# A change to a kernel

A Trainium2 kernel in raw Bass for eight cores. Each change is traced through the code before it is run; then its result is given, and at the end why.

## The inputs

From the reference program:

~~~python
D_MODEL = 1024
BATCH = 8
SEQ = 2048
DEPTH = 1
GLA_HEADS = 4
GLA_DK = 64
GLA_DV = 128
GLA_GATE_RANK = 16
GLA_GATE_NORMALIZER = 16.0
GLA_CHUNK = 64
MLA_HEADS = 8
MLA_NOPE = 64
MLA_ROPE = 32
MLA_QK = MLA_NOPE + MLA_ROPE
MLA_V = 64
MLA_Q_RANK = 256
MLA_KV_RANK = 128
ROPE_BASE = 10000.0
Q_BLOCK = 128
GLA_WIDTH = GLA_HEADS * GLA_DV
MLA_WIDTH = MLA_HEADS * MLA_V
MIX_WIDTH = GLA_WIDTH + MLA_WIDTH
IN_SPLITS = (GLA_HEADS * GLA_DK, GLA_HEADS * GLA_DK, GLA_WIDTH, GLA_WIDTH,
             GLA_GATE_RANK, GLA_GATE_RANK, MLA_Q_RANK, MLA_KV_RANK, MLA_ROPE)
IN_WIDTH = sum(IN_SPLITS)
N_GROUPS = 4
EXPERTS_PER_GROUP = 8
TOP_K_IN_GROUP = 2
D_EXPERT = 256
EPS = 1e-6
kernel_name = 'hybrid_gla_mla_hmoe_encoder_block'
def setup_inputs(seed: int = 0) -> dict:
    key = jax.random.key(seed)
    ks = jax.random.split(key, 24)
    L = DEPTH
    f32 = jnp.float32
    def nrm(k, shape, fan_in):
        return jax.random.normal(k, shape, f32) * fan_in ** -0.5
    def gain(k, shape):
        return 1.0 + 0.05 * jax.random.normal(k, shape, f32)
    def bias(k, shape):
        return 0.01 * jax.random.normal(k, shape, f32)
    return {
        'x': jax.random.normal(ks[0], (BATCH, SEQ, D_MODEL), f32),
        'positions': jnp.broadcast_to(jnp.arange(SEQ, dtype=jnp.int32)[None, :], (BATCH, SEQ)),
        'norm1_gain': gain(ks[1], (L, D_MODEL)),
        'w_in': nrm(ks[2], (L, D_MODEL, IN_WIDTH), D_MODEL),
        'gla_gk_fwd_w': nrm(ks[3], (L, GLA_GATE_RANK, GLA_HEADS * GLA_DK), GLA_GATE_RANK),
        'gla_gk_fwd_b': bias(ks[4], (L, GLA_HEADS * GLA_DK)),
        'gla_gk_bwd_w': nrm(ks[5], (L, GLA_GATE_RANK, GLA_HEADS * GLA_DK), GLA_GATE_RANK),
        'gla_gk_bwd_b': bias(ks[6], (L, GLA_HEADS * GLA_DK)),
        'gla_out_gain': gain(ks[7], (L, GLA_DV)),
        'mla_q_gain': gain(ks[8], (L, MLA_Q_RANK)),
        'mla_w_qb': nrm(ks[9], (L, MLA_Q_RANK, MLA_HEADS * MLA_QK), MLA_Q_RANK),
        'mla_kv_gain': gain(ks[10], (L, MLA_KV_RANK)),
        'mla_w_kvb': nrm(ks[11], (L, MLA_KV_RANK, MLA_HEADS * (MLA_NOPE + MLA_V)), MLA_KV_RANK),
        'q_norm_gain': gain(ks[12], (L, MLA_QK)),
        'k_norm_gain': gain(ks[13], (L, MLA_QK)),
        'w_out': nrm(ks[14], (L, MIX_WIDTH, D_MODEL), MIX_WIDTH),
        'norm2_gain': gain(ks[15], (L, D_MODEL)),
        'w_router_group': nrm(ks[16], (L, D_MODEL, N_GROUPS), D_MODEL),
        'b_router_group': bias(ks[17], (L, N_GROUPS)),
        'w_router_expert': nrm(ks[18], (L, D_MODEL, N_GROUPS * EXPERTS_PER_GROUP), D_MODEL),
        'b_router_expert': bias(ks[19], (L, N_GROUPS * EXPERTS_PER_GROUP)),
        'w_expert_gate': nrm(ks[20], (L, N_GROUPS, EXPERTS_PER_GROUP, D_MODEL, D_EXPERT), D_MODEL),
        'w_expert_up': nrm(ks[21], (L, N_GROUPS, EXPERTS_PER_GROUP, D_MODEL, D_EXPERT), D_MODEL),
        'w_expert_down': nrm(ks[22], (L, N_GROUPS, EXPERTS_PER_GROUP, D_EXPERT, D_MODEL), D_EXPERT),
    }
~~~

## The kernel

This version passes the check below. Parts that the changes do not touch are left out, as marked.

~~~python
import contextlib
import math
import numpy as np
import ml_dtypes
import concourse.bass as bass
import concourse.mybir as mybir
from concourse.bass_utils import run_bass_kernel_spmd
F32 = mybir.dt.float32
BF16 = mybir.dt.bfloat16
I32 = mybir.dt.int32
ALU = mybir.AluOpType
AF = mybir.ActivationFunctionType
AX = mybir.AxisListType
S_LEN = 2048
D = 1024
NT = 16
EPS = 1e-6
PI = math.pi
HT = 96
CAP = 2 * HT
HROW = D
HW = HROW // 2
# ... lines 23 to 28 left out
class Op:
    __slots__ = ("eng", "fn", "deps", "signal", "sig", "dma", "dsem", "dval", "alld", "n", "seg", "idx", "nbytes", "tag", "raw")
class Sched:
    ENGS = ("pe", "act", "dve", "pool", "sp")
    def __init__(self, nc, n_dma_sems=None):
        self.nc = nc
        self.ops = {e: [] for e in self.ENGS}
        self.n_dma_sems = dict(n_dma_sems or {"pool": 64, "sp": 24, "act": 8, "dve": 8, "pe": 8})
        self.dma_count = {e: 0 for e in self.ENGS}
        self.tiles = {}
# ... lines 39 to 58 left out
    def alias(self, new_names, old_names):
        if self.stopped:
            return
        for nn in new_names:
            tn = self.t(nn)
            for on in old_names:
                to = self.t(on)
                if to.w is not None:
                    tn.r.append(to.w)
                tn.r.extend(to.r)
    def barrier(self):
# ... lines 70 to 72 left out
        for e in self.ENGS:
            for o in reversed(self.ops[e]):
                if not o.dma:
                    lasts.append(o)
                    break
        lasts.extend(self.dma_since_barrier)
        self.dma_since_barrier = []
# ... lines 80 to 86 stand in the diff
        o.raw = raw
        o.n = n
        o.nbytes = nbytes
        o.seg = self.seg
        o.idx = self.nops
        self.nops += 1
        o.eng = eng
        o.fn = fn
        o.dma = dma
        o.signal = False
        o.sig = 0
        deps = {}
        reads = self._tl(reads)
        writes = self._tl(writes)
        for t in reads:
            if t.w is not None:
                deps[id(t.w)] = (t.w, "raw")
            if t.name[0] == "P" and t.name[1:].isdigit():
                for r in t.r:
                    if id(r) not in deps and r.eng != eng:
                        deps[id(r)] = (r, "war")
        for t in writes:
            if t.w is not None and id(t.w) not in deps:
                deps[id(t.w)] = (t.w, "waw")
# ... lines 111 to 116 stand in the diff
            self.pending[eng] = []
        o.alld = [p for p, _k in deps.values()]
        reads = list(dict.fromkeys(reads))
        o.tag = ("R:" + ",".join(t.name for t in reads) + " W:" + ",".join(t.name for t in writes))
        dl = []
        for p, kind in deps.values():
# ... lines 123 to 128 left out
        o.deps = dl
# ... lines 130 to 158 left out
    def reschedule(self):
# ... lines 160 to 169 left out
        for sg in sorted(segs):
            ops = segs[sg]
# ... lines 172 to 236 left out
        self.ops = new
    def emit(self, es, final_wait_ops=()):
# ... lines 239 to 241 left out
        sems = {e: es.enter_context(nc.semaphore("s_" + e)) for e in self.ENGS}
        dsems = {e: [es.enter_context(nc.semaphore("d_%s_%d" % (e, i)))
# ... lines 244 to 259 left out
        for e in self.ENGS:
            ops = self.ops[e]
            if not ops:
                continue
            def body(engine, e=e, ops=ops):
# ... lines 265 to 275 left out
                for o in ops:
# ... lines 277 to 283 left out
                    if o.raw:
                        o.fn(engine, plain_wait)
# ... lines 286 to 299 left out
SB_BASE = 16640
SB_END = 229376
class Alloc:
# ... lines 303 to 310 left out
    def __call__(self, name, shape, dt, at=None):
# ... lines 312 to 315 left out
        if at is None:
            at = self.off
# ... lines 318 to 320 left out
def bcast_ap(ap, pattern):
    return bass.AP(ap.tensor, ap.offset, [list(ap.ap[0])] + [list(p) for p in pattern])
def build(debug=False, stop_after=None):
    nc = bass.Bass("TRN2", target_bir_lowering=False)
    dr = lambda n, s, dt=F32: nc.dram_tensor(n, list(s), dt, kind="ExternalInput")
# ... lines 326 to 329 left out
    gkf_w = dr("gla_gk_fwd_w", [16, 256])
    gkf_b = dr("gla_gk_fwd_b", [1, 256])
    gkb_w = dr("gla_gk_bwd_w", [16, 256])
    gkb_b = dr("gla_gk_bwd_b", [1, 256])
# ... lines 334 to 338 left out
    gqn_d = dr("q_norm_gain", [1, 96])
    gkn_d = dr("k_norm_gain", [1, 96])
# ... lines 341 to 346 left out
    wexp_d = dr("w_exp", [32 * 128 * 3, 2048])
# ... lines 348 to 356 left out
    wbf = nc.dram_tensor("w_bf", [32 * 128, 6144], BF16, kind="Internal")
# ... lines 358 to 363 left out
    hbuf = nc.dram_tensor("h2_rows", [32 * S_LEN + HT, HW], F32, kind="Internal")
    S = Sched(nc)
    A = Alloc(nc)
    op = S.op
    final_ops = []
    with contextlib.ExitStack() as es:
        PW = [es.enter_context(nc.psum_tensor("pb%d" % i, [128, 1024], F32)) for i in range(4)]
        PWb = [p.bitcast(BF16) for p in PW]
        P = [PW[i // 2][:, (i % 2) * 512:(i % 2) * 512 + 512] for i in range(8)]
        Pb = [PWb[i // 2][:, (i % 2) * 1024:(i % 2) * 1024 + 1024] for i in range(8)]
        PN = ["P%d" % i for i in range(8)]
# ... lines 375 to 379 left out
        def dma(q, out, in_, reads=(), writes=(), **kw):
            return op(q, lambda e: e.dma_start(out=out, in_=in_, **kw), reads=reads, writes=writes, dma=True,
                      nbytes=fsz(out) * 4 * 128)
        def act(out, in_, func, reads, writes, **kw):
            return op("act", lambda e: e.activation(out=out, in_=in_, func=func, **kw), reads=reads, writes=writes,
                      n=fsz(out))
        def rsqrt_act(out, in_, n, reads, writes):
            act(out, in_, AF.Ln, reads, writes, scale=1.0 / n, bias=EPS)
            act(out, out, AF.Exp, writes, writes, scale=-0.5)
        def tt(eng, out, in0, in1, o, reads, writes):
            return op(eng, lambda e: e.tensor_tensor(out=out, in0=in0, in1=in1, op=o), reads=reads, writes=writes,
                      n=fsz(out))
        def ts(eng, out, in0, s1, s2, o0, o1, reads, writes):
            if o1 is None:
                return op(eng, lambda e: e.tensor_scalar(out=out, in0=in0, scalar1=s1, scalar2=None, op0=o0),
                          reads=reads, writes=writes, n=fsz(out))
            return op(eng, lambda e: e.tensor_scalar(out=out, in0=in0, scalar1=s1, scalar2=s2, op0=o0, op1=o1),
                      reads=reads, writes=writes, n=fsz(out))
        def stt(out, in0, sc, in1, o0, o1, reads, writes):
            return op("dve", lambda e: e.scalar_tensor_tensor(out=out, in0=in0, scalar=sc, in1=in1, op0=o0, op1=o1),
                      reads=reads, writes=writes, n=fsz(out))
        def mm(out, lhsT, rhs, start, stop, reads, writes):
            return op("pe", lambda e: e.matmul(out, lhsT=lhsT, rhs=rhs, start=start, stop=stop),
                      reads=reads, writes=writes, n=fsz(rhs) * (4 if rhs.dtype == F32 else 1))
        def tr(out, in_, ident, reads, writes):
            return op("pe", lambda e: e.transpose(out=out, in_=in_, identity=ident), reads=reads, writes=writes, n=128)
        def cp(eng, out, in_, reads, writes):
            if eng == "act":
                return act(out, in_, AF.Copy, reads, writes)
            return op(eng, lambda e: e.tensor_copy(out=out, in_=in_), reads=reads, writes=writes, n=fsz(out))
        def memset(eng, ap, val, writes):
            return op(eng, lambda e: e.memset(ap, val), writes=writes, n=fsz(ap))
        def bcast_row(dram, n):
            return bass.AP(dram, 0, [[0, 128], [1, n]])
        K1 = 1024
        ident = A("ident", [128, 128], BF16)
        M0 = SB_BASE + 256
# ... lines 417 to 424 left out
        def region(base, end):
            st = [base]
            def al(name, shape, dt):
                esz = 2 if dt == BF16 else 4
                nb = (int(np.prod(shape[1:])) * esz + 63) // 64 * 64
                at = st[0]
# ... lines 431 to 434 left out
        mixM = A("mixM", [128, 4, S_LEN], BF16, at=M0)
        qhT = A("qhT", [128, 8, S_LEN], BF16, at=QH0)
        khT = A("khT", [128, 8, S_LEN], BF16, at=KH0)
        vA = A("vA", [128, 4, NT, 192], BF16, at=VA0)
        rp = region(WKP, SB_END)
        gout = rp("gout", [128, 1], F32)
        R = region(W0, WKP)
# ... lines 442 to 444 left out
        hT = R("hT", [128, 8, 1024], BF16)
        wm = R("w_in_mla", [128, 8, 416], BF16)
        wqb = R("wqb", [128, 2, 768], BF16)
        wkvb = R("wkvb", [128, 1024], BF16)
        wg = R("w_in_gla", [128, 8, 1568], BF16)
# ... lines 450 to 456 stand in the diff
        posi = R("posi", [128, NT], I32)
        posf = R("posf", [128, NT], F32)
        lrb = R("lrb", [64, 1], F32)
        sqj = R("sqj", [128, D], BF16)
# ... lines 461 to 463 left out
        ab = [R("ab%d" % i, [128, 384], BF16) for i in range(2)]
        abT = [R("abT%d" % i, [128, 3, 128], BF16) for i in range(2)]
        sqn = R("sqn", [128, 16, 96], BF16)
        rg = [R("rg%d" % i, [128, 16, 32], F32) for i in range(2)]
        rg2 = R("rg2", [128, 16, 48], F32)
        rb = R("rb", [128, 16, 32], F32)
        qkf = [R("qkf%d" % i, [128, 16, 96], BF16) for i in range(2)]
        MR = region(M0, QH0)
        qkst = [MR("qkst%d" % i, [128, 512], F32) for i in range(3)]
        vst = [MR("vst%d" % i, [128, 512], BF16) for i in range(2)]
# ... lines 474 to 479 stand in the diff
        ki = TR("ki", [128, NT, 16], I32)
        rr = TR("rr", [128, NT, 16], F32)
# ... lines 482 to 490 stand in the diff
        dma("sp", ident[:, :], ident_d[:, :], writes=["ident"])
        dma("sp", g1[:, :], bcast_row(g1_d, D), writes=["g1"])
        dma("sp", xt[1][:, :], x_d[128:256, :], writes=["xt1"])
        dma("act", posi[:, :], pos_d[:, :], writes=["posi"])
        dma("act", invf[:, :], invf_d[:, :], writes=["invf"])
        memset("pool", gcol[:, :], 1.0, ["gcol"])
        dma("pool", wm[:, :, :], win_d.ap()[:, 1568:1984].rearrange("(c p) n -> p c n", p=128), writes=["wm"])
        dma("pool", wqb[:, :, :], wqb_d.ap().rearrange("(c p) n -> p c n", p=128), writes=["wqb"])
        dma("pool", wkvb[:, :], wkvb_d[:, :], writes=["wkvb"])
        dma("pool", wg[:, :, :], win_d.ap()[:, 0:1568].rearrange("(c p) n -> p c n", p=128), writes=["wg"])
        memset("pool", wlr[:, :, :], 0.0, ["wlr"])
        dma("pool", wlr[:, :, 0:16], win_d.ap()[:, 1536:1552].rearrange("(c p) n -> p c n", p=128), reads=["wlr"], writes=["wlr"])
# ... lines 503 to 522 stand in the diff
            tt("dve", ang[:, :, :], bcast_ap(invf[:, 0:16], [[0, NT], [1, 16]]), pb_, ALU.mult, ["invf", "posf"], ["ang"])
            tt("dve", rr[:, :, :], bcast_ap(invf[:, 16:32], [[0, NT], [1, 16]]), pb_, ALU.mult, ["invf", "posf"], ["rr"])
            tt("dve", ang[:, :, :], ang[:, :, :], rr[:, :, :], ALU.add, ["ang", "rr"], ["ang"])
            ts("dve", kk[:, :, :], ang[:, :, :], 1.0 / (2 * PI), None, ALU.mult, None, ["ang"], ["kk"])
            cp("dve", ki[:, :, :], kk[:, :, :], ["kk"], ["ki"])
            cp("dve", kk[:, :, :], ki[:, :, :], ["ki"], ["kk"])
# ... lines 529 to 547 left out
        def hslot(t):
            return slice((t % 8) * 128, (t % 8) * 128 + 128)
        def hname(t):
            return "hT_%d" % (t // 4 % 2)
        def st_A1(t):
# ... lines 553 to 555 left out
            sI = "A%d" % i
# ... lines 557 to 567 left out
        def st_E1a(t):
            i = t % 2
            sI = "_%d" % i
# ... lines 571 to 575 left out
            rsqrt_act(stq[i][:, 2:4], stq[i][:, 0:2], 256, ["stqA" + sI], ["stqB" + sI])
            cp("act", krr[i][:, :], P[0][:, 384:416], ["P0"], ["krr" + sI])
            stt(ab[i][:, 0:256], P[0][:, 0:256], stq[i][:, 2:3], gqa[:, 0:256], ALU.mult, ALU.mult,
                ["P0", "stqB" + sI, "gqa"], ["ab" + sI])
            stt(ab[i][:, 256:384], P[0][:, 256:384], stq[i][:, 3:4], gqa[:, 256:384], ALU.mult, ALU.mult,
                ["P0", "stqB" + sI, "gqa"], ["ab" + sI])
# ... lines 582 to 591 stand in the diff
            i = t % 2
            sI = "_%d" % i
            for nb in range(2):
                for kc in range(2):
                    mm(P[2 + nb][:, 0:384], abT[i][:, kc, :], wqb[:, kc, nb * 384:(nb + 1) * 384], kc == 0, kc == 1,
                       ["abT" + sI, "wqb"], [PN[2 + nb]])
# ... lines 598 to 612 left out
            tt("dve", rg[i][:, 0:8, :].rearrange("p (b h) d -> p b h d", b=2), q_ps[:, :, :, 64:96],
               bcast_ap(rq, [[4, 2], [1, 4], [0, 32]]), ALU.mult, ["P2", "P3", "stqC" + sI], ["rg" + sI])
            rk_ = stq[i][:, 16:17]
            tt("dve", qkf[i][:, 8:16, 0:64], kv_ps[:, :, 0:64], bcast_ap(rk_, [[1, 8], [0, 64]]), ALU.mult,
               ["P4", "P5", "stqC" + sI], ["qkf" + sI])
            tt("dve", rg[i][:, 8:16, :], bcast_ap(krr[i][:, :], [[0, 8], [1, 32]]), bcast_ap(rk_, [[1, 8], [0, 32]]), ALU.mult,
               ["krr" + sI, "stqC" + sI], ["rg" + sI])
# ... lines 620 to 627 stand in the diff
            tt("pool", rb[:, :, :], rg2[:, :, 16:48], c2, ALU.mult, ["rg2", "cs"], ["rb"])
            tt("pool", qkf[i][:, :, 64:96], rg[i][:, :, :], rb[:, :, :], ALU.add, ["rg" + sI, "rb"], ["qkf" + sI])
        def st_Lt(t, half):
# ... lines 631 to 654 stand in the diff
                if kind == "q":
                    lhsT = wg[:, kc, idx * 128:(idx + 1) * 128]
                elif kind == "k":
                    lhsT = wg[:, kc, 256 + idx * 128:256 + (idx + 1) * 128]
                elif kind == "g":
                    lhsT = wg[:, kc, 1024 + idx * 128:1024 + (idx + 1) * 128]
# ... lines 661 to 684 stand in the diff
        st_A1(0)
        st_A1(1)
        rope_tables()
        for step in range(NT + 5):
            def has(k):
                return 0 <= step - k < NT
# ... lines 691 to 706 left out
            if bq:
                b2_block(*bq.pop(0))
            if has(3):
                st_Lt(step - 3, 1)
            if has(2):
                st_Lr(step - 2)
            while bq:
# ... lines 714 to 725 stand in the diff
        R = region(WK0, WKP)
        pbuf = [R("pbuf%d" % i, [128, 2, 512], BF16) for i in range(3)]
        rcb = R("rcb", [128, 512], F32)
        dec = R("dec", [128, 4, 32], F32)
        D1A = WK0 + 8 * K1 + 512
# ... lines 731 to 735 left out
        t63 = R("t63", [128, NCQ], F32)
        EbL = [R("gtE%d" % i, [128, QW], F32) for i in range(2)]
        smask = R("smask", [128, QW], BF16)
# ... lines 739 to 749 stand in the diff
            for j, kn in enumerate(("q", "k")):
                r0 = ((hp * 4 + qd) * 2 + j) * 128
                dma("sp", PVf[:, 4 * qd:4 * qd + 4, 768 + j * 128:896 + j * 128],
                    qksp[r0:r0 + 128, :].rearrange("p (t n) -> p t n", t=4),
                    reads=["qksp%s%d%d" % (kn, hp, qd)], writes=["%sw%d" % (kn, qd)])
        def lr_load(i):
# ... lines 756 to 771 stand in the diff
            hp, r_ = divmod(itd, 8)
            qd, d_ = divmod(r_, 2)
            dh = d_ * 2 + hp
            G = GL[itd % 2]
            gn, fn = "G%d" % (itd % 2), "Fc"
# ... lines 777 to 822 left out
            pv = Pb[7][:, 0:512].rearrange("p (t n) -> p t n", t=4)
            for tq in range(4):
                tr(pv[:, tq, :], kdT[:, tq * 128:(tq + 1) * 128], ident[:, :], ["kdT", "ident"], ["P7"])
            cp("dve", kd[:, 4 * qd:4 * qd + 4, dh * 128:(dh + 1) * 128], pv, ["P7"], ["kd"])
            if hp == 0 and d_ == 1:
# ... lines 828 to 851 stand in the diff
                co = (dh % 2) * 256
                mm(P[pbk][:, co:co + 256], kd[rows, t, dh * 128:(dh + 1) * 128], PVb[rows, t, 1536 + hp * 256:1792 + hp * 256],
# ... lines 854 to 861 stand in the diff
        for h in range(8):
            even = (h % 2 == 0)
            vrows = slice(0, 64) if even else slice(64, 128)
# ... lines 865 to 875 left out
            for qg in range(4):
                qsl = slice(qg * 512, (qg + 1) * 512)
                ob = 4 + (it % 2)
                for kp in range(9):
                    if kp < 8:
                        g_ = it * 8 + kp
# ... lines 882 to 886 left out
                        act(pbuf[g_ % 3][:, :, :].rearrange("p a n -> p (a n)"), PW[sw][:, :], AF.Exp, [PN[2 * sw], PN[2 * sw + 1]],
                            ["pbuf%d" % (g_ % 3)], scale=scale)
                    if kp >= 1:
                        g_ = it * 8 + kp - 1
                        for u in range(2):
                            kt = 2 * (kp - 1) + u
                            mm(P[ob][:, :], vA[:, h // 2, kt, vo:vo + 128], pbuf[g_ % 3][:, u, :], kt == 0, kt == 15,
# ... lines 894 to 900 stand in the diff
                    d2_step(2 * (it - 16))
                    d2_step(2 * (it - 16) + 1)
                it += 1
        S.alias(["wo"], ["kd"])
        dma("sp", wo[:, :, :], wobf.ap().rearrange("(c p) n -> p c n", p=128), reads=["wobf"], writes=["wo"])
        S.barrier()
# ... lines 907 to 910 left out
        HB0 = QH0 + 16 * K1
        NHB = 8
        X = PVf
        hbF = A("hb2", [128, NHB, HW], F32, at=HB0)
# ... lines 915 to 923 stand in the diff
        masks = VR("masks", [128, 256], BF16)
        lgA = VR("lgA", [128, NT, 36], F32)
        wr = VR("wr", [128, 8, 36], BF16)
        rbias = VR("rbias", [128, 36], F32)
        R = region(WK0 + 8 * K1, WKP)
# ... lines 929 to 950 left out
        posI = [posA[:, q_, :, :] for q_ in range(4)]
# ... lines 952 to 955 left out
        M1R = region(M0 + 24 * K1, HB0)
        sil = [M1R("sil%d" % b, [128, 2 * CAP], F32) for b in range(2)]
        hid = [M1R("hid%d" % b, [128, 2 * CAP], BF16) for b in range(2)]
        SLOTS = [(KH0, "A"), (M0 + 12 * K1, "B"), (M0, "B"), (KD0, "C"), (KD0 + 12 * K1, "C"), (VA0, "B")]
# ... lines 960 to 966 stand in the diff
        def load_w(i):
            e_ = ORDER[i]
            s_ = i % NRING
# ... lines 970 to 976 stand in the diff
            return op("pool", lambda e: e.indirect_dma_start(out=out, out_offset=oo, in_=in_, in_offset=io, **kw),
                      reads=reads, writes=writes, dma=True, nbytes=fsz(in_) * 2 * 128)
        dma("sp", masks[:, :], masks_d[:, :], writes=["masks"])
        memset("pool", onesf[:, :], 1.0, ["onesf"])
        dma("sp", xt2[0][:, :], x_d[0:128, :], writes=["xt2_0"])
        dma("sp", g2[:, :], bcast_row(g2_d, D), writes=["g2"])
# ... lines 983 to 989 left out
        NR0 = 32 * S_LEN
        nload = [0]
        def red(out, in_, o, reads, writes):
            return op("dve", lambda e: e.tensor_reduce(out=out, in_=in_, axis=AX.X, op=o), reads=reads, writes=writes,
                      n=fsz(in_))
        def tile_D3(t):
# ... lines 996 to 1016 stand in the diff
                    mm(ov[:, hp, :], vt, smb[par][:, hp, 0, :], True, False, ["vtok", "smb%d" % par], [PN[obk]])
                    mm(ov[:, hp, :], vt, smb[par][:, hp, 1, :], False, False, ["vtok", "smb%d" % par], [PN[obk]])
                    for d_ in range(2):
                        dh = d_ * 2 + hp
                        for c in range(2):
                            n = t * 2 + c
                            cb = pcol(d_, hp, "qb") + c * 64
# ... lines 1024 to 1039 stand in the diff
            b = t % NHB
            xn = "X%d" % t
            if t + 1 < NT:
                dma("sp", xt2[(t + 1) % 2][:, :], x_d[(t + 1) * 128:(t + 2) * 128, :], writes=["xt2_%d" % ((t + 1) % 2)])
            for ch in range(2):
                pbk = 4 + ch
# ... lines 1046 to 1065 left out
        def route(q):
            u = q % 2
            n_ = lambda s: s + "_%d" % u
# ... lines 1069 to 1118 left out
            for k in range(2):
                tt("dve", pr32[u][:, k, :, :], oh32[u][:, k, :, :], rk[u][:, :, :], ALU.mult, [n_("oh32"), n_("rk")],
                   [n_("pr32")])
            red(pos[u][:, :, :], pr32[u][:, :, :, :], ALU.add, [n_("pr32")], [n_("pos")])
            cp("dve", posI[q], pos[u][:, :, :], [n_("pos")], ["posI%d" % q])
            for j in range(4):
# ... lines 1125 to 1136 stand in the diff
            load_w(i)
        mm(P[7][:, 0:32], onesb[:, :], AC[:, NT, :], True, True, ["onesb", "AC%d" % NT], ["P7"])
        cp("dve", cntF[:, :], P[7][:, 0:32], ["P7"], ["cntF"])
        red(flagF[:, 0:1], cntF[:, :], ALU.max, ["cntF"], ["flagF"])
        ts("dve", flagF[:, 1:2], flagF[:, 0:1], float(CAP), None, ALU.is_gt, None, ["flagF"], ["flagF"])
# ... lines 1142 to 1157 left out
        all_sc = ["hs_%d_%d" % (t, k) for t in range(NT) for k in range(2)]
        S.seg += 1
        S.noresched.add(S.seg)
        NHS, NXT, NY = 4, 3, 2
        hs = [A("hs%d" % b, [HT, 2, HW], F32, at=HB0 + 4096 * b) for b in range(NHS)]
# ... lines 1163 to 1165 left out
        S.alias(["hs%d" % b for b in range(NHS)], ["hbA%d" % b for b in range(NHB)])
        yv = [A("yv%d" % b, [HT, 2, D], F32, at=KH0 + 16 * K1 + 8192 * b) for b in range(NY)]
        S.alias(["yv%d_%d_%d" % (b, s, c) for b in range(NY) for s in range(2) for c in range(2)],
                ["xt2_0", "xt2_1", "g2", "h2t0", "h2t1"])
        S.alias(["sil0", "sil1", "hid0", "hid1"], ["SstA3"])
        NE = 32
# ... lines 1172 to 1178 stand in the diff
            for half in range(2):
                bk = half
                pv = Pb[bk][:, 0:4 * CAP].rearrange("p (c n) -> p c n", c=4)
                for kc in range(4):
                    for s in range(2):
                        k_ = half * 4 + kc
# ... lines 1185 to 1187 left out
        def m_GU(i):
            s_ = i % NRING
# ... lines 1190 to 1193 left out
            for m in range(2):
                bk = 2 + 2 * u + m
# ... lines 1196 to 1202 left out
        def m_D(i):
            e_ = ORDER[i]
            s_ = i % NRING
# ... lines 1206 to 1208 left out
            for s in range(2):
                for ch in range(2):
                    bk = 6 + ch
# ... lines 1212 to 1217 left out
        def m_S(i):
            e_ = ORDER[i]
# ... lines 1220 to 1270 left out
        def tail_pool(e, wait_op):
            n0 = has_over(e, wait_op)
            with e.If(n0 > 0):
# ... lines 1274 to 1279 left out
                with e.Fori(0, n):
                    grab(e, f_["idx"])
                    e.indirect_dma_start(out=fhF[:, :], out_offset=None, in_=hbuf[:, :],
                                         in_offset=bass.IndirectOffsetOnAxis(ap=fI[0:HT, 0:1], axis=0)).then_inc(f_["ld3"], 16)
                    for c in range(3):
                        e.indirect_dma_start(out=fw[:, c * 2048:(c + 1) * 2048], out_offset=None, in_=wexp_d[:, :],
                                             in_offset=bass.IndirectOffsetOnAxis(ap=fI[:, 1 + c:2 + c], axis=0)).then_inc(f_["ld%d" % c], 16)
# ... lines 1287 to 1332 left out
        def tail_act(e, wait_op):
            n0 = has_over(e, wait_op)
            with e.If(n0 > 0):
# ... lines 1336 to 1338 left out
                with e.Fori(0, n):
                    grab(e, f_["sl"])
                    e.activation(out=fsil[:, :], in_=P[1][:, 0:2 * HT], func=AF.Silu).then_inc(f_["sl2"], 1)
        def tail_dve(e, wait_op):
            n0 = has_over(e, wait_op)
            with e.If(n0 > 0):
# ... lines 1345 to 1364 left out
                with e.Fori(0, n):
# ... lines 1366 to 1390 left out
                    e.tensor_copy(out=fxT[:, :, :], in_=Pb[0][:, 0:8 * HT].rearrange("p (c n) -> p c n", c=8)).then_inc(f_["x"], 1)
                    grab(e, f_["sl2"])
                    e.tensor_tensor(out=fhid[:, :], in0=fsil[:, :], in1=P[2][:, 0:2 * HT], op=ALU.mult).then_inc(f_["h"], 1)
# ... lines 1394 to 1411 left out
        for en, fn in (("pool", tail_pool), ("pe", tail_pe), ("act", tail_act), ("dve", tail_dve)):
# ... lines 1413 to 1427 left out
        S.emit(es, final_wait_ops=final_ops)
    return nc
def make_consts():
    ident = np.eye(128, dtype=np.float32).astype(ml_dtypes.bfloat16)
    j = np.arange(128)[:, None]
    i = np.arange(128)[None, :]
    same = (j // 64) == (i // 64)
    mf = (same & (j <= i)).astype(np.float32)
    mb = (same & (j > i)).astype(np.float32)
    masks = np.concatenate([mf, mb], axis=1).astype(ml_dtypes.bfloat16)
# ... lines 1438 to 1449 left out
    lrb = np.zeros((64, 1), np.float32)
    lrb[16, 0] = 1.0
# ... lines 1452 to 1494 left out
~~~

## The check

Each version is built for the chip and then run in the instruction-level simulator with its race detector on. The run must end, and the outputs must be finite and agree with the reference within bounds. A version can fail by a data race, a semaphore race, a deadlock, NaN or inf, wrong values, a read of memory that it has not written, or a refusal by the build. The simulator fills memory that was never written with NaN and refuses most reads of bytes that still belong to an earlier tile.

## Change 1, to the kernel above

~~~diff
--- before.py
+++ after.py
@@ -80,7 +80,7 @@
         for e in self.ENGS:
             self.pending[e] = list(lasts)
         self.seg += 1
-    def op(self, eng, fn, reads=(), writes=(), dma=False, n=64, nbytes=0, raw=False):
+    def op(self, eng, fn, reads=(), writes=(), dma=False, n=64, nbytes=0, raw=False, after=()):
         if self.stopped:
             return None
         o = Op()
@@ -111,6 +111,8 @@
             for r in t.r:
                 if id(r) not in deps:
                     deps[id(r)] = (r, "war")
+        for p in after:
+            deps[id(p)] = (p, "raw")
         if self.pending[eng]:
             for p in self.pending[eng]:
                 deps[id(p)] = (p, "raw")
@@ -450,7 +452,7 @@
         wlr = R("wlr", [128, 8, 64], BF16)
         cs = R("cs", [128, NT, 64], F32)
         gqa = R("gqa", [128, 384], F32)
-        gqk = R("gqkr", [128, 16, 32], F32)
+        gqk = R("gqkr", [128, 2, 32], F32)
         gcol = R("gcol", [128, 2], F32)
         st1 = R("st1", [128, 8], F32)
         invf = R("invf", [128, 32], F32)
@@ -474,6 +476,7 @@
         sgst = [MR("sgst%d" % i, [128, 512], BF16) for i in range(2)]
         lrst = MR("lrst", [64, 512], F32)
         pad0 = MR("pad0", [HT, HW], F32)
+        waug = MR("waug", [64, 512], F32)
         TR = region(KH0, VA0)
         ang = TR("ang", [128, NT, 16], F32)
         kk = TR("kk", [128, NT, 16], F32)
@@ -482,9 +485,18 @@
         yy = TR("yy", [128, NT, 16], F32)
         m_ = TR("m_", [128, NT, 16], F32)
         ORDER = [g_ * 8 + j for j in range(8) for g_ in range(4)]
-        def stage_w(i):
-            e_ = ORDER[i]
-            dma("pool", wbf[e_ * 128:(e_ + 1) * 128, :], bass.AP(wexp_d, e_ * 128 * 6144, [[6144, 128], [1, 6144]]), writes=["wbf%d" % e_])
+        NPC = 4
+        PCW = 6144 // NPC
+        npc = [0]
+        def stage_piece(after=()):
+            if npc[0] >= 32 * NPC:
+                return
+            e_ = ORDER[npc[0] // NPC]
+            c_ = npc[0] % NPC
+            npc[0] += 1
+            op("pool", lambda e: e.dma_start(out=wbf[e_ * 128:(e_ + 1) * 128, c_ * PCW:(c_ + 1) * PCW],
+                                             in_=bass.AP(wexp_d, e_ * 128 * 6144 + c_ * PCW, [[6144, 128], [1, PCW]])),
+               writes=["wbf%d_%d" % (e_, c_)], dma=True, nbytes=PCW * 4 * 128, after=after)
             S.dma_since_barrier.pop()
         S.noresched.add(S.seg)
         dma("sp", xt[0][:, :], x_d[0:128, :], writes=["xt0"])
@@ -503,20 +515,23 @@
         dma("pool", wlr[:, :, 32:48], win_d.ap()[:, 1552:1568].rearrange("(c p) n -> p c n", p=128), reads=["wlr"], writes=["wlr"])
         dma("act", gqa[:, 0:256], bcast_row(gqa_d, 256), writes=["gqa"])
         dma("act", gqa[:, 256:384], bcast_row(gkva_d, 128), writes=["gqa"])
-        dma("act", gqk[:, 0:8, :], bass.AP(gqn_d, 64, [[0, 128], [0, 8], [1, 32]]), writes=["gqk"])
-        dma("act", gqk[:, 8:16, :], bass.AP(gkn_d, 64, [[0, 128], [0, 8], [1, 32]]), writes=["gqk"])
+        dma("act", gqk[:, 0, :], bass.AP(gqn_d, 64, [[0, 128], [1, 32]]), writes=["gqk"])
+        dma("act", gqk[:, 1, :], bass.AP(gkn_d, 64, [[0, 128], [1, 32]]), writes=["gqk"])
         dma("act", gcol[0:64, 0:1], bass.AP(gqn_d, 0, [[1, 64], [1, 1]]), reads=["gcol"], writes=["gcol"])
         dma("act", gcol[0:64, 1:2], bass.AP(gkn_d, 0, [[1, 64], [1, 1]]), reads=["gcol"], writes=["gcol"])
         dma("act", lrb[:, :], lrb_d[:, :], writes=["lrb"])
         dma("act", gout[:, :], go_d[:, :], writes=["gout"])
+        memset("pool", waug[:, :], 0.0, ["waug"])
+        dma("act", waug[0:16, 0:256], gkf_w[:, :], reads=["waug"], writes=["waug"])
+        dma("act", waug[16:17, 0:256], gkf_b[:, :], reads=["waug"], writes=["waug"])
+        dma("act", waug[16:17, 256:512], gkb_b[:, :], reads=["waug"], writes=["waug"])
+        dma("act", waug[32:48, 256:512], gkb_w[:, :], reads=["waug"], writes=["waug"])
         memset("pool", vA[:, :, :, 64:128], 1.0, ["vA1"])
         memset("pool", pad0[:, :], 0.0, ["pad0"])
         dma("pool", wrbf[:, 0:4], wrg_d[:, :], writes=["wrbf"])
         dma("pool", wrbf[:, 4:36], wre_d[:, :], writes=["wrbf"])
         dma("pool", wobf[:, :], wout_d[:, :], writes=["wobf"])
         S.dma_since_barrier = S.dma_since_barrier[:-3]
-        for i in range(16):
-            stage_w(i)
         def rope_tables():
             cp("dve", posf[:, :], posi[:, :], ["posi"], ["posf"])
             pb_ = bcast_ap(posf[:, :], [[1, NT], [0, 16]])
@@ -582,10 +597,10 @@
         def st_E1b(t):
             i = t % 2
             sI = "_%d" % i
-            p1v = Pb[1][:, 0:384].rearrange("p (c n) -> p c n", c=3)
+            p1v = Pb[0][:, 0:384].rearrange("p (c n) -> p c n", c=3)
             for c in range(3):
-                tr(p1v[:, c, :], ab[i][:, c * 128:(c + 1) * 128], ident[:, :], ["ab" + sI, "ident"], ["P1"])
-            cp("act", abT[i][:, :, :], p1v, ["P1"], ["abT" + sI])
+                tr(p1v[:, c, :], ab[i][:, c * 128:(c + 1) * 128], ident[:, :], ["ab" + sI, "ident"], ["P0"])
+            cp("act", abT[i][:, :, :], p1v, ["P0"], ["abT" + sI])
         q_ps = PW[1][:, :].rearrange("p (b n) -> p b n", b=2)[:, :, 0:384].rearrange("p b (h d) -> p b h d", h=4)
         kv_ps = PW[2][:, :].rearrange("p (h d) -> p h d", h=8)
         def st_E2(t):
@@ -620,8 +635,11 @@
         def st_Lr(t):
             i = t % 2
             sI = "_%d" % i
-            tt("pool", rg2[:, :, 0:32], rg[i][:, :, :], gqk[:, :, :], ALU.mult, ["rg" + sI, "gqk"], ["rg2"])
-            tt("pool", rg2[:, :, 32:48], rg[i][:, :, 0:16], gqk[:, :, 0:16], ALU.mult, ["rg" + sI, "gqk"], ["rg2"])
+            k2 = lambda a: a.rearrange("p (k h) d -> p k h d", k=2)
+            tt("pool", k2(rg2[:, :, 0:32]), k2(rg[i][:, :, :]), bcast_ap(gqk[:, 0, :], [[32, 2], [0, 8], [1, 32]]), ALU.mult,
+               ["rg" + sI, "gqk"], ["rg2"])
+            tt("pool", k2(rg2[:, :, 32:48]), k2(rg[i][:, :, 0:16]), bcast_ap(gqk[:, 0, :], [[32, 2], [0, 8], [1, 16]]), ALU.mult,
+               ["rg" + sI, "gqk"], ["rg2"])
             c1 = bcast_ap(cs[:, t, 0:32], [[0, 16], [1, 32]])
             c2 = bcast_ap(cs[:, t, 32:64], [[0, 16], [1, 32]])
             tt("pool", rg[i][:, :, :], rg2[:, :, 0:32], c1, ALU.mult, ["rg2", "cs"], ["rg" + sI])
@@ -631,24 +649,26 @@
             i = t % 2
             sI = "_%d" % i
             tsl = slice(t * 128, (t + 1) * 128)
-            p6v = Pb[6][:, :].rearrange("p (h n) -> p h n", h=8)
+            p6v = Pb[1][:, :].rearrange("p (h n) -> p h n", h=8)
             for h in range(8):
-                tr(p6v[0:96, h, :], qkf[i][:, 8 * half + h, :], ident[:, :], ["qkf" + sI, "ident"], ["P6"])
+                tr(p6v[0:96, h, :], qkf[i][:, 8 * half + h, :], ident[:, :], ["qkf" + sI, "ident"], ["P1"])
             if half == 0:
-                ts("dve", qhT[0:96, :, tsl], p6v[0:96, :, :], gcol[0:96, 0:1], None, ALU.mult, None, ["P6", "gcol"],
+                ts("dve", qhT[0:96, :, tsl], p6v[0:96, :, :], gcol[0:96, 0:1], None, ALU.mult, None, ["P1", "gcol"],
                    ["qhT_%d" % (t // 4)])
             else:
-                act(khT[0:96, :, tsl], p6v[0:96, :, :], AF.Identity, ["P6", "gcol"], ["khT"], scale=gcol[0:96, 1:2])
-        nst = {"qk": 0, "sg": 0}
+                act(khT[0:96, :, tsl], p6v[0:96, :, :], AF.Identity, ["P1", "gcol"], ["khT"], scale=gcol[0:96, 1:2])
+        nst = {"qk": 0, "sg": 0, "b": 0}
         def b2_block(g, kind, idx):
             gs = slice((g % 2) * 512, (g % 2) * 512 + 512)
             hn = "hT_%d" % (g % 2)
+            bk = 6 + nst["b"] % 2
+            nst["b"] += 1
             if kind == "v":
                 t = 4 * g + idx
                 for kc in range(8):
-                    mm(P[7][:, :], hT[:, kc, hslot(t)], wg[:, kc, 512:1024], kc == 0, kc == 7, [hn, "wg"], ["P7"])
+                    mm(P[bk][:, :], hT[:, kc, hslot(t)], wg[:, kc, 512:1024], kc == 0, kc == 7, [hn, "wg"], [PN[bk]])
                 st_ = vst[t % 2]
-                cp("dve", st_[:, :], P[7][:, :], ["P7"], ["vst%d" % (t % 2)])
+                cp("dve", st_[:, :], P[bk][:, :], [PN[bk]], ["vst%d" % (t % 2)])
                 dma("sp", vsp[t * 128:(t + 1) * 128, :], st_[:, :], reads=["vst%d" % (t % 2)], writes=["vsp%d" % t])
                 return
             for kc in range(8):
@@ -661,24 +681,24 @@
                 else:
                     lhsT = wlr[:, kc, :]
                 mrows = 64 if kind == "lr" else 128
-                mm(P[7][0:mrows, :], lhsT, hT[:, kc, gs], kc == 0, kc == 7, [hn, "wg", "wlr"], ["P7"])
+                mm(P[bk][0:mrows, :], lhsT, hT[:, kc, gs], kc == 0, kc == 7, [hn, "wg", "wlr"], [PN[bk]])
             if kind in ("q", "k"):
                 u = nst["qk"] % 3
                 nst["qk"] += 1
                 if kind == "q":
-                    ts("dve", qkst[u][:, :], P[7][:, :], 0.125, None, ALU.mult, None, ["P7"], ["qkst%d" % u])
+                    ts("dve", qkst[u][:, :], P[bk][:, :], 0.125, None, ALU.mult, None, [PN[bk]], ["qkst%d" % u])
                 else:
-                    cp("dve", qkst[u][:, :], P[7][:, :], ["P7"], ["qkst%d" % u])
+                    cp("dve", qkst[u][:, :], P[bk][:, :], [PN[bk]], ["qkst%d" % u])
                 r0 = ((idx * 4 + g) * 2 + (0 if kind == "q" else 1)) * 128
                 dma("sp", qksp[r0:r0 + 128, :], qkst[u][:, :], reads=["qkst%d" % u], writes=["qksp%s%d%d" % (kind, idx, g)])
             elif kind == "g":
                 u = nst["sg"] % 2
                 nst["sg"] += 1
-                act(sgst[u][:, :], P[7][:, :], AF.Silu, ["P7"], ["sgst%d" % u])
+                act(sgst[u][:, :], P[bk][:, :], AF.Silu, [PN[bk]], ["sgst%d" % u])
                 r0 = (idx * 4 + g) * 128
                 dma("sp", sgsp[r0:r0 + 128, :], sgst[u][:, :], reads=["sgst%d" % u], writes=["sgsp%d" % idx])
             else:
-                act(lrst[:, :], P[7][0:64, :], AF.Identity, ["P7", "lrb"], ["lrst"], bias=lrb[:, :])
+                act(lrst[:, :], P[bk][0:64, :], AF.Identity, [PN[bk], "lrb"], ["lrst"], bias=lrb[:, :])
                 dma("sp", lrsp[g * 64:(g + 1) * 64, :], lrst[:, :], reads=["lrst"], writes=["lrsp%d" % g])
         B2Q = [[("k", 0), ("k", 1), ("q", 0)], [("q", 1), ("v", 0), ("v", 1)], [("v", 2), ("v", 3), ("lr", 0)],
                [("g", 0), ("g", 1), ("g", 2), ("g", 3)]]
@@ -714,12 +734,21 @@
                 b2_block(*bq.pop(0))
             if has(1):
                 st_E1b(step - 1)
+            if step >= 2:
+                stage_piece()
+                stage_piece()
         S.barrier()
-        for s in range(2):
-            dma("act", bass.AP(hbuf, s * HT * HW, [[HW, HT], [S_LEN * HW, 32], [1, HW]]),
-                bcast_ap(pad0[:, :], [[0, 32], [1, HW]]), reads=["pad0"], writes=["hpre%d" % s])
-        dma("act", bass.AP(hbuf, 32 * S_LEN * HW, [[HW, HT], [1, HW]]), pad0[:, :], reads=["pad0"], writes=["hpre2"])
-        S.dma_since_barrier = S.dma_since_barrier[:-3]
+        NPAD = 8
+        def pad_piece(i, after):
+            if i == 0:
+                op("sp", lambda e: e.dma_start(out=bass.AP(hbuf, 32 * S_LEN * HW, [[HW, HT], [1, HW]]), in_=pad0[:, :]),
+                   reads=["pad0"], writes=["hpre0"], dma=True, nbytes=HT * HW * 4, after=after)
+                S.dma_since_barrier.pop()
+            s_, g_ = divmod(i, 4)
+            op("sp", lambda e: e.dma_start(out=bass.AP(hbuf, g_ * 8 * S_LEN * HW + s_ * HT * HW, [[HW, HT], [S_LEN * HW, 8], [1, HW]]),
+                                           in_=bcast_ap(pad0[:, :], [[0, 8], [1, HW]])),
+               reads=["pad0"], writes=["hpre%d" % (i + 1)], dma=True, nbytes=HT * 8 * HW * 4, after=after)
+            S.dma_since_barrier.pop()
         PVf = A("PV", [128, NT, D], F32, at=W0)
         PVb = PVf.bitcast(BF16)
         kd = A("kd", [128, NT, 512], BF16, at=KD0)
@@ -739,11 +768,9 @@
         kdT = R("kdT", [128, QW], BF16)
         MR = region(M0 + 8 * K1, M0 + 12 * K1)
         lrw = [MR("lrw%d" % i, [64, QW], F32) for i in range(2)]
-        waug = A("waug", [64, 512], F32, at=M0 + 14 * K1)
         PCOL = {}
         for i, nm in enumerate([(d_, hp, k_) for d_ in (0, 1) for hp in (0, 1) for k_ in ("qr", "kr", "qb")]):
             PCOL[nm] = i * 128
-        memset("pool", waug[:, :], 0.0, ["waug"])
         memset("pool", smask[:, :], 1.0, ["smask"])
         memset("pool", smask[:, :].rearrange("p (c j) -> p c j", j=64)[:, :, 0:1], 0.0, ["smask"])
         def qk_load(hp, qd):
@@ -756,16 +783,10 @@
             qd = i % 4
             dma("sp", lrw[i % 2][:, :], lrsp[qd * 64:(qd + 1) * 64, :], reads=["lrsp%d" % qd], writes=["lrw%d" % (i % 2)])
         lr_load(0)
-        dma("sp", waug[0:16, 0:256], gkf_w[:, :], reads=["waug"], writes=["waug"])
-        dma("sp", waug[16:17, 0:256], gkf_b[:, :], reads=["waug"], writes=["waug"])
-        dma("sp", waug[16:17, 256:512], gkb_b[:, :], reads=["waug"], writes=["waug"])
-        dma("sp", waug[32:48, 256:512], gkb_w[:, :], reads=["waug"], writes=["waug"])
         qk_load(0, 0)
         lr_load(1)
         for qd in range(1, 4):
             qk_load(0, qd)
-        for i in range(16, 32):
-            stage_w(i)
         def pvw(qd, col):
             return PVb[:, 4 * qd:4 * qd + 4, col:col + 128]
         def d1_iter(itd):
@@ -828,24 +849,25 @@
                 qk_load(1, qd)
         cnt = {"e": 0}
         Sst = [A("Sst%d" % i, [128, 32, 128], BF16, at=(KH0, KH0 + 8 * K1, QH0, QH0 + 8 * K1)[i]) for i in range(4)]
-        Sf = [A("Sf%d" % i, [128, 128], F32, at=D1A + i * 512) for i in range(4)]
+        Sf = [[A("Sf%d_%d" % (i, v), [128, 128], F32, at=D1A + i * 1024 + v * 512) for v in range(2)] for i in range(4)]
         sgT = A("sgT", [128, 4, S_LEN], BF16, at=VA0)
         wo = A("wo", [128, 8, D], BF16, at=KD0)
         def d2_begin():
-            S.alias(["Sf%s%d" % (u, i) for u in "AB" for i in range(4)], ["G0", "G1"])
+            S.alias(["Sf%s%d_%d" % (u, i, v) for u in "AB" for i in range(4) for v in range(2)], ["G0", "G1"])
             S.alias(["SstA%d" % i for i in range(4)], ["khT", "qhT_0", "qhT_1", "qhT_2", "qhT_3"])
             S.alias(["vtok"], ["qw%d" % q for q in range(4)] + ["kw%d" % q for q in range(4)])
             dma("sp", PVb[:, :, 1536:2048], vsp.ap().rearrange("(t p) n -> p t n", p=128), reads=["vsp%d" % t for t in range(NT)],
                 writes=["vtok"])
             for dh in range(4):
-                memset("pool", Sf[dh][:, :], 0.0, ["SfA%d" % dh, "SfB%d" % dh])
+                memset("pool", Sf[dh][0][:, :], 0.0, ["SfA%d_0" % dh, "SfB%d_0" % dh])
         def d2_step(step):
             for dh in range(4):
                 d_, hp = divmod(dh, 2)
                 n = step if d_ == 0 else 31 - step
                 t, c = divmod(n, 2)
                 rows = slice(c * 64, (c + 1) * 64)
-                cp("pool", Sst[dh][:, n, :], Sf[dh][:, :], ["SfA%d" % dh, "SfB%d" % dh], ["SstA%d" % dh])
+                sv = step % 2
+                cp("pool", Sst[dh][:, n, :], Sf[dh][sv][:, :], ["SfA%d_%d" % (dh, sv), "SfB%d_%d" % (dh, sv)], ["SstA%d" % dh])
                 if step == 31:
                     continue
                 pbk = 6 + dh // 2
@@ -854,8 +876,9 @@
                    True, True, ["kd", "vtok"], [PN[pbk]])
                 for u, nm in ((0, "SfA%d" % dh), (1, "SfB%d" % dh)):
                     pr_ = slice(u * 64, u * 64 + 64)
-                    stt(Sf[dh][pr_, :], Sf[dh][pr_, :], dec[pr_, dh, n:n + 1], P[pbk][pr_, co + u * 128:co + u * 128 + 128],
-                        ALU.mult, ALU.add, [nm, "dec", PN[pbk]], [nm])
+                    stt(Sf[dh][1 - sv][pr_, :], Sf[dh][sv][pr_, :], dec[pr_, dh, n:n + 1],
+                        P[pbk][pr_, co + u * 128:co + u * 128 + 128],
+                        ALU.mult, ALU.add, ["%s_%d" % (nm, sv), "dec", PN[pbk]], ["%s_%d" % (nm, 1 - sv)])
         S.alias(["mixM_0", "mixM_1"], ["qkst%d" % i for i in range(3)] + ["vst0", "vst1"])
         scale = 96 ** -0.5
         it = 0
@@ -894,7 +917,11 @@
                                ["vA%d" % kt, "vA1", "pbuf%d" % (g_ % 3)], [PN[ob]])
                 op("dve", lambda e, vrows=vrows, srows=srows, ob=ob: e.reciprocal(out=rcb[vrows, :], in_=P[ob][srows, :]),
                    reads=[PN[ob]], writes=["rcb"], n=2500)
-                tt("dve", mixM[vrows, h // 2, qsl], P[ob][vrows, :], rcb[vrows, :], ALU.mult, [PN[ob], "rcb"], ["mixM_%d" % (h // 2)])
+                mo = tt("dve", mixM[vrows, h // 2, qsl], P[ob][vrows, :], rcb[vrows, :], ALU.mult, [PN[ob], "rcb"], ["mixM_%d" % (h // 2)])
+                stage_piece([mo])
+                stage_piece([mo])
+                if 7 <= it < 15:
+                    pad_piece(it - 7, [mo])
                 if it < 16:
                     d1_iter(it)
                 else:
@@ -915,9 +942,9 @@
         hb2 = hbF.bitcast(BF16)
         WR_ = region(WK0, WK0 + 8 * K1)
         smb = [WR_("smb%d" % i, [128, 2, 2, 128], BF16) for i in range(2)]
-        sqoL = [WR_("sqo%d" % i, [128, 256], F32) for i in range(2)]
-        rsoL = [WR_("rso%d" % i, [128, 256], F32) for i in range(2)]
-        t1oL = [WR_("t1o%d" % i, [128, 256], F32) for i in range(2)]
+        sqo = WR_("sqo", [128, 512], F32)
+        rso = WR_("rso", [128, 512], F32)
+        t1o = WR_("t1o", [128, 512], F32)
         VR = region(VA0 + 16 * K1, VA0 + 24 * K1)
         sqj2 = VR("sqj2", [128, D], BF16)
         onesf = VR("onesf", [128, 128], F32)
@@ -960,7 +987,7 @@
         RING_DEPS = {"A": ["SstA0", "SstA1"],
                      "B": ["mixM_%d" % i for i in range(4)] + ["sgT%d" % t for t in range(NT)] +
                           ["SstA2", "SstA3"],
-                     "C": ["wo"] + ["%s%d" % (n_, i) for n_ in ("smb", "sqo", "rso", "t1o") for i in range(2)]}
+                     "C": ["wo"] + ["smb0", "smb1", "sqo", "rso", "t1o"]}
         ring_at = [o_ for o_, _k in SLOTS]
         NRING = len(ring_at)
         wsl = [A("wsl%d" % i, [128, 6144], BF16, at=ring_at[i]) for i in range(NRING)]
@@ -970,7 +997,7 @@
             extra = []
             if i < NRING:
                 extra = RING_DEPS[SLOTS[s_][1]]
-            dma("sp", wsl[s_][:, :], wbf[e_ * 128:(e_ + 1) * 128, :], reads=["wbf%d" % e_], writes=["wgu%d" % s_, "wdn%d" % s_] + extra)
+            dma("sp", wsl[s_][:, :], wbf[e_ * 128:(e_ + 1) * 128, :], reads=["wbf%d_%d" % (e_, c_) for c_ in range(NPC)], writes=["wgu%d" % s_, "wdn%d" % s_] + extra)
         def idma(out, out_idx, in_, in_idx, reads, writes, **kw):
             oo = None if out_idx is None else bass.IndirectOffsetOnAxis(ap=out_idx, axis=0)
             io = None if in_idx is None else bass.IndirectOffsetOnAxis(ap=in_idx, axis=0)
@@ -996,21 +1023,21 @@
             tsl = slice(t * 128, (t + 1) * 128)
             pvt = "PV%d" % t
             pcol = lambda d_, hp, k_: PCOL[(d_, hp, k_)]
+            o2 = PW[1][:, :].rearrange("p (a n) -> p a n", a=2)[:, :, 0:256]
             for par in range(2):
                 rows = slice(par * 64, (par + 1) * 64)
-                scv = P[par][:, :].rearrange("p (a b n) -> p a b n", a=2, b=2)
+                scv = P[0][:, :].rearrange("p (a b n) -> p a b n", a=2, b=2)
                 for hp in range(2):
                     for d_ in range(2):
                         ck, cq = pcol(d_, hp, "kr"), pcol(d_, hp, "qr")
-                        mm(scv[:, hp, d_, :], PVb[rows, t, ck:ck + 128], PVb[rows, t, cq:cq + 128], True, True, [pvt], [PN[par]])
+                        mm(scv[:, hp, d_, :], PVb[rows, t, ck:ck + 128], PVb[rows, t, cq:cq + 128], True, True, [pvt], [PN[0]])
                 mk = bcast_ap(masks[:, 0:256], [[0, 2], [1, 256]])
                 tt("dve", smb[par][:, :, :, :].rearrange("p a b n -> p a (b n)"),
-                   P[par][:, :].rearrange("p (a m) -> p a m", a=2), mk, ALU.mult, [PN[par], "masks"], ["smb%d" % par])
+                   P[0][:, :].rearrange("p (a m) -> p a m", a=2), mk, ALU.mult, [PN[0], "masks"], ["smb%d" % par])
             for par in range(2):
                 rows = slice(par * 64, (par + 1) * 64)
-                obk = 2
-                oc = par * 256
-                ov = P[obk][:, oc:oc + 256].rearrange("p (a n) -> p a n", a=2)
+                obk = 2 + par
+                ov = P[obk][:, 0:256].rearrange("p (a n) -> p a n", a=2)
                 for hp in range(2):
                     h = hp * 2 + par
                     vt = PVb[:, t, 1536 + h * 128:1664 + h * 128]
@@ -1024,16 +1051,14 @@
                             last = (d_ == 1 and c == 1)
                             mm(ov[:, hp, c * 64:(c + 1) * 64], Sst[dh][rows, n, :], PVb[rows, t, cb:cb + 64],
                                False, last, ["SstA%d" % dh, pvt], [PN[obk]])
-                sqo, rso, t1o = sqoL[par], rsoL[par], t1oL[par]
-                sP = "%d" % par
-                act(sqo[:, :], P[obk][:, oc:oc + 256], AF.Square, [PN[obk]], ["sqo" + sP])
-                mm(P[3][:, oc:oc + 256], onesf[:, :], sqo[:, :], True, True, ["onesf", "sqo" + sP], [PN[3]])
-                rsqrt_act(rso[:, :], P[3][:, oc:oc + 256], 128, [PN[3]], ["rso" + sP])
-                stt(t1o[:, :], P[obk][:, oc:oc + 256], gout[:, 0:1], rso[:, :], ALU.mult, ALU.mult, [PN[obk], "gout", "rso" + sP], ["t1o" + sP])
-                for hp in range(2):
-                    h = hp * 2 + par
-                    tt("pool", sgT[:, h, tsl], t1o[:, hp * 128:(hp + 1) * 128], sgT[:, h, tsl], ALU.mult,
-                       ["t1o" + sP, "sgT"], ["sgT%d" % t])
+            a2 = lambda x: x[:, :].rearrange("p (a n) -> p a n", a=2)
+            act(a2(sqo), o2, AF.Square, ["P2", "P3"], ["sqo"])
+            mm(P[1][:, :], onesf[:, :], sqo[:, :], True, True, ["onesf", "sqo"], ["P1"])
+            rsqrt_act(rso[:, :], P[1][:, :], 128, ["P1"], ["rso"])
+            stt(a2(t1o), o2, gout[:, 0:1], a2(rso), ALU.mult, ALU.mult, ["P2", "P3", "gout", "rso"], ["t1o"])
+            s0 = sgT[:, 0, tsl]
+            sg4 = bass.AP(s0.tensor, s0.offset, [list(s0.ap[0]), [S_LEN, 2], [2 * S_LEN, 2], [1, 128]])
+            tt("pool", sg4, t1o[:, :].rearrange("p (a b n) -> p a b n", a=2, b=2), sg4, ALU.mult, ["t1o", "sgT"], ["sgT%d" % t])
             S.alias(["X%d" % t], [pvt, "vtok"])
         def tile_EF(t):
             tsl = slice(t * 128, (t + 1) * 128)
@@ -1125,12 +1150,14 @@
                 b = (4 * q + j) % NHB
                 for k in range(2):
                     idma(hbuf[:, :], posA[:, q, k, j:j + 1], hbF[:, b, :], None,
-                         ["posI%d" % q, "hbA%d" % b] + ["hpre%d" % i for i in range(3)], ["hs_%d_%d" % (4 * q + j, k)])
+                         ["posI%d" % q, "hbA%d" % b] + ["hpre%d" % i for i in range(9)], ["hs_%d_%d" % (4 * q + j, k)])
         for t in range(NT + 1):
             if t < NT:
                 tile_D3(t)
             if t >= 1:
                 tile_EF(t - 1)
+                for _ in range(2):
+                    stage_piece([S.ops["pool"][-1]])
                 if (t - 1) % 4 == 3:
                     route((t - 1) // 4)
         for i in range(NRING):
@@ -1172,7 +1199,7 @@
         def hs_load(i):
             e_ = ORDER[i]
             dma("sp", hs[i % NHS][:, :, :], bass.AP(hbuf, e_ * S_LEN * HW, [[HW, HT], [HT * HW, 2], [1, HW]]),
-                reads=all_sc + ["hpre%d" % i for i in range(3)], writes=["hs%d" % (i % NHS)])
+                reads=all_sc + ["hpre%d" % i for i in range(9)], writes=["hs%d" % (i % NHS)])
         def m_T(i):
             h_, x_ = hs[i % NHS].bitcast(BF16), xT[i % NXT]
             hn, xn = "hs%d" % (i % NHS), "xT%d" % (i % NXT)
~~~

### Trace

1. The hunks, in order.
- `op` gains `after`, added to `deps` as "raw".
- `gqk` shrinks to [128, 2, 32]; its two loads and its two reads in `st_Lr` change.
- `waug` moves into `MR` (region M0..QH0); its memset and four loads move to the prologue.
- `stage_w` becomes `stage_piece`: 128 pieces of 1536 columns, names `wbf%d_%d`.
- `st_E1b` moves from P1 to P0, `st_Lt` from P6 to P1, `b2_block` alternates P6/P7.
- The `hbuf` padding becomes `pad_piece`, on "sp", inside the attention loop, names `hpre0..8`.
- `Sf` is double-buffered by `step % 2`.
- `sqo`, `rso`, `t1o` become single [128, 512] F32 tiles; `RING_DEPS["C"]` follows.
- `load_w`, the scatter and `hs_load` read the new names.
- `tile_D3`: scores in P0, outputs in P2/P3, norm sum in P1, one fused product into `sgT`.

2. Are all pieces staged? Phase 1 runs step 2..20, 19 steps × 2 = 38. Attention runs it = 0..31 (8 heads × 4 groups), × 2 = 64, total 102. The D3 loop offers 16 × 2 = 32; 26 are used and the rest return at `npc[0] >= 128`. All 128 are traced before `load_w`, which reads the four names. 4 × 1536 = 6144. The F32 to BF16 cast is issued on "pool", the only queue that casts. `self.ops["pool"][-1]` is an earlier op, so `after` forms no cycle.

3. `gqk`. `bcast_ap(gqk[:, 0, :], [[32, 2], [0, 8], [1, 32]])` reads row 0 for heads 0..7 and row 1 for heads 8..15, highest element 63 of 64. The 16-wide read takes the first 16 of each row, as `gqk[:, :, 0:16]` did. Values are unchanged.

4. Banks in phase 1. `tr` into `Pb[0]` writes "P0", so it is ordered after the readers `cp krr` and the two `stt`; the next projection into P0 waits on `cp abT`. Lines 691 to 706 are left out; in the printed part `st_E1b(step - 1)` is the last call of the step that uses a PSUM bank. `st_Lt` and `b2_block` carry the bank name on every write and read, and each "v" group starts with `kc == 0`. Lines 557 to 567 are left out.

5. Where does `waug` lie now? `MR = region(M0, QH0)` with sizes rounded to 64 bytes:
- `qkst` 3 × 2048 = 0..6144
- `vst` 2 × 1024 = 6144..8192
- `sgst` 2 × 1024 = 8192..10240
- `lrst` 2048 = 10240..12288
- `pad0` HW = 512 F32 = 2048 = 12288..14336
- `waug` 14336..16384

That equals the old `M0 + 14 * K1`. `mixM` spans 4 × 2048 × 2 = 16384 bytes from M0, pair j at 4096·j. `waug` sits in the upper half of pair 3 (heads 6, 7, it ≥ 24), columns 1024..2047, first written at it = 26. Its reader is presumably `d1_iter`, called for it < 16 only; lines 777 to 822 are left out. The address and last use are as before, and the barrier after phase 1 covers the moved loads.

6. `pad0` against `mixM`. `pad0` occupies pair 3, columns 0..1023. The first writes there are `tt("dve", mixM[vrows, h // 2, qsl], ...)` at h = 6, qg = 0 (it = 24, bytes 12288..13312) and qg = 1 (it = 25). They write the name "mixM_3". `pad_piece` reads `pad0` under the name "pad0" at it = 7..14, each `after=[mo]`. Is the read complete before the write at it = 24?

7. Name edges. The printed alias is `S.alias(["mixM_0", "mixM_1"], [qkst..., "vst0", "vst1"])`; it names neither "mixM_3" nor "pad0". It is also traced before the loop, and `alias` copies `to.r` at that moment, so it could not hold readers traced at it = 7..14. The loop tail is printed whole in the diff and adds no alias. "hpre%d" is read only by the scatter and `hs_load`, far later. `S.dma_since_barrier.pop()` also keeps these DMAs out of the barrier after attention. No printed edge links "pad0" readers to "mixM_3".

8. An indirect order through the queue? The Trainium skill, "DMA: Bandwidth & Descriptors", states that completion is not FIFO per issuing engine and that only the full semaphore count shows that the data landed. A wait on a later "sp" DMA that runs on fewer DMA engines therefore need not order the pad DMAs, unless a semaphore is reused. "sp" has 24 semaphores; lines 244 to 299, which handle reuse, are left out. Counting "sp" DMAs after the last pad (it = 14, traced before `d1_iter(14)`): at most two `lr_load` for itd 14 and 15, the `vtok` load of `d2_begin`, then nothing printed until `wo` after the loop. `qk_load(1, qd)` comes at itd 1, 3, 5, 7. After the first pad (it = 7, two DMAs): 7 further pads, 2 of `qk_load(1, 3)`, up to 9 `lr_load`, 1 `vtok`, about 19, under 24. Reuse does not come round before it = 24.

9. Before the change these DMAs were on "act", right after the barrier, a queue with 8 semaphores and a full attention phase ahead; the same missing alias was tolerated there, by a mechanism in omitted lines. The move puts the last read at it = 14 on "sp", where step 8 finds no later event that both follows its completion and precedes the DVE write. The SBUF read of `pad0` and the write of `mixM` pair 3 are unordered.

10. Pad coverage. i = 0..7 gives s_ = 0, 1 and g_ = 0..3, eight experts each, plus the tail rows as "hpre0"; names 0..8 match `range(9)`.

11. `Sf`. Eight tiles of 512 bytes, D1A..D1A + 4096, twice the old span. Step 0 reads version 0 (memset) and writes version 1 in both halves; step 1 copies version 1, writes 0; step 31 copies version 1, written at step 30. The recurrence holds. The alias covers "G0" and "G1"; their sizes are in left-out lines 731 to 735.

12. `tile_D3`. `WR_`: 2 × 1024 + 3 × 2048 = 8192, exactly the region. P0 is rewritten for par 1 after the DVE read, by WAR. `o2` is P2[0:256] and P3[0:256], ordered (par, hp, n). `sg4` steps S_LEN for par and 2·S_LEN for hp, giving h = 2·hp + par; largest offset stays within the 8192-element row. The 512-column matmul fills P1, one bank. Any other users of P1 in `tile_EF` and `route` would be in left-out lines.

13. Weighing. Values, counts, shapes and space close. The open fault is steps 6 to 9: the `pad_piece` DMAs read `pad0` with no edge to the `mixM_3` write at it = 24. It is absent from the dependency graph on every schedule, so the race detector should report it in attention. The doubt is an order supplied by the omitted semaphore code. The forecast is a data race.

Verdict before the run: it fails with a data race (chance of passing: 36 in 100).

### Result

The version passed the check. It also gave the right result on a Trainium2 chip.

## Why change 1 passed

A near version failed with a data race:

~~~text
PsumBankConflict: PSUM bank conflict (core 0): PE WRITE(pb0) and the earlier PE WRITE(pb0) both use PSUM bank 1, partitions 0-31, and nothing orders them: the earlier instruction is PE instruction #2320 and engine PE is only synchronized with PE instructions through #2308. PSUM collision: two Tensor Engine matmuls from different row tiles (stationary operands at SBUF partitions 0 and 64, tiling mode 64x128) write the same PSUM bank quadrant (partitions 0-127 and 0-127) without ordering. The PE array runs different row tiles of one tiling mode concurrently; on trn2 this is NRT error 1004 (PSUM_COLLISION) at 4 or more fp32 columns per matmul and silently wrong sums at 1-2 columns.
[cut]
~~~

From that version to this one:

~~~diff
--- before.py
+++ after.py
@@ -1024,6 +1024,5 @@
             pvt = "PV%d" % t
             pcol = lambda d_, hp, k_: PCOL[(d_, hp, k_)]
-            obk = 1 + t % 2
-            ov = P[obk][:, :].rearrange("p (a n) -> p a n", a=4)
+            o2 = PW[1][:, :].rearrange("p (a n) -> p a n", a=2)[:, :, 0:256]
             for par in range(2):
                 rows = slice(par * 64, (par + 1) * 64)
@@ -1038,9 +1037,11 @@
             for par in range(2):
                 rows = slice(par * 64, (par + 1) * 64)
+                obk = 2 + par
+                ov = P[obk][:, 0:256].rearrange("p (a n) -> p a n", a=2)
                 for hp in range(2):
                     h = hp * 2 + par
                     vt = PVb[:, t, 1536 + h * 128:1664 + h * 128]
-                    mm(ov[:, h, :], vt, smb[par][:, hp, 0, :], True, False, ["vtok", "smb%d" % par], [PN[obk]])
-                    mm(ov[:, h, :], vt, smb[par][:, hp, 1, :], False, False, ["vtok", "smb%d" % par], [PN[obk]])
+                    mm(ov[:, hp, :], vt, smb[par][:, hp, 0, :], True, False, ["vtok", "smb%d" % par], [PN[obk]])
+                    mm(ov[:, hp, :], vt, smb[par][:, hp, 1, :], False, False, ["vtok", "smb%d" % par], [PN[obk]])
                     for d_ in range(2):
                         dh = d_ * 2 + hp
@@ -1049,12 +1050,14 @@
                             cb = pcol(d_, hp, "qb") + c * 64
                             last = (d_ == 1 and c == 1)
-                            mm(ov[:, h, c * 64:(c + 1) * 64], Sst[dh][rows, n, :], PVb[rows, t, cb:cb + 64],
+                            mm(ov[:, hp, c * 64:(c + 1) * 64], Sst[dh][rows, n, :], PVb[rows, t, cb:cb + 64],
                                False, last, ["SstA%d" % dh, pvt], [PN[obk]])
-            act(sqo[:, :], P[obk][:, :], AF.Square, [PN[obk]], ["sqo"])
-            mm(P[3][:, :], onesf[:, :], sqo[:, :], True, True, ["onesf", "sqo"], [PN[3]])
-            rsqrt_act(rso[:, :], P[3][:, :], 128, [PN[3]], ["rso"])
-            stt(t1o[:, :], P[obk][:, :], gout[:, 0:1], rso[:, :], ALU.mult, ALU.mult, [PN[obk], "gout", "rso"], ["t1o"])
-            tt("pool", sgT[:, :, tsl], t1o[:, :].rearrange("p (a n) -> p a n", a=4), sgT[:, :, tsl], ALU.mult,
-               ["t1o", "sgT"], ["sgT%d" % t])
+            a2 = lambda x: x[:, :].rearrange("p (a n) -> p a n", a=2)
+            act(a2(sqo), o2, AF.Square, ["P2", "P3"], ["sqo"])
+            mm(P[1][:, :], onesf[:, :], sqo[:, :], True, True, ["onesf", "sqo"], ["P1"])
+            rsqrt_act(rso[:, :], P[1][:, :], 128, ["P1"], ["rso"])
+            stt(a2(t1o), o2, gout[:, 0:1], a2(rso), ALU.mult, ALU.mult, ["P2", "P3", "gout", "rso"], ["t1o"])
+            s0 = sgT[:, 0, tsl]
+            sg4 = bass.AP(s0.tensor, s0.offset, [list(s0.ap[0]), [S_LEN, 2], [2 * S_LEN, 2], [1, 128]])
+            tt("pool", sg4, t1o[:, :].rearrange("p (a b n) -> p a b n", a=2, b=2), sg4, ALU.mult, ["t1o", "sgT"], ["sgT%d" % t])
             S.alias(["X%d" % t], [pvt, "vtok"])
         def tile_EF(t):
~~~

The riskiest place is the output group of `tile_D3`. In `mm(ov[:, hp, c * 64:(c + 1) * 64], Sst[dh][rows, n, :], ...)` the stationary operand starts at partition 0 for par 0 and at 64 for par 1, so these are two row tiles. The deciding rule is that different row tiles of one tiling mode must not write one bank quadrant without an order. The message states it, and the Trainium skill, "PSUM — Partial Sum Buffer", agrees.

The earlier kernel put both parities in bank 2 (`obk = 2`). It was protected because `act(sqo[:, :], P[obk][:, oc:oc + 256], AF.Square, ...)` and the `stt` into `t1o` read the bank between them, so par 1 waited for reads on ScalarE and VectorE. This change moves both reads after both parities, and `obk = 2 + par` replaces that wait with separate banks, read together as `o2`.

The near version also moved the Square but used `obk = 1 + t % 2` for both parities. At even t that is bank 1 of `pb0`, as reported. The pair is likely the `Sst` matmuls of par 0 and par 1, which match partitions 0 and 64 and mode 64x128.

The scores share `P[0]` across parities, but `tt("dve", smb[par]...` reads it in between. The run on a chip gave the right result. The near version on a chip: not run.

The trace in hindsight. Step 9 went wrong: "The SBUF read of `pad0` and the write of `mixM` pair 3 are unordered", repeated in step 13 as "absent from the dependency graph on every schedule". The passing version contains these accesses and no race was reported.

Step 7 found no printed edge, which is true; steps 9 and 13 took that for no edge at all. Step 7 checked the loop tail but did not note that lines at the head of the `for h in range(8)` body are left out. The printed code showed the gap: `lrw` at `M0 + 8 * K1` lies under `mixM` pair 2 and `pad0` under pair 3, already in the passing kernel, yet only "mixM_0" and "mixM_1" are aliased in print. An unseen order was likely; which line supplies it is not shown.

Step 12 listed P2 and P3 without asking about row tiles, or what wait left with the moved Square. The counts hold: 38 + 64 + 26 = 128 pieces, 14336, 8192.

To carry over. When a change moves or fuses the PSUM read that stood between two matmul groups, check whether their stationary operands start at different partitions. If they do, in one tiling mode and into one bank quadrant, the groups need separate banks or an order between them, such as the wait for another engine's read.
